# A change to a kernel

A Trainium2 kernel in raw Bass. Each change is traced through the code before it is run; then its result is given, and at the end why.

## The inputs

From the reference program:

~~~python
D_MODEL = 1024
BATCH = 1
SEQ = 512
DEPTH = 2
GRID_W = 64
CTX_LEN = 256
POOL_WINDOWS = (2, 4, 8, 16)
POOL_GROUPS = len(POOL_WINDOWS)
POOL_DIM = D_MODEL // 4
POOL_GROUP_DIM = POOL_DIM // POOL_GROUPS
HG_HEADS = 4
HG_DK = 128
HG_DV = (D_MODEL // 4) // HG_HEADS
HG_QK = HG_HEADS * HG_DK
HG_V = HG_HEADS * HG_DV
HG_CHUNK = 64
MLA_HEADS = 8
MLA_NOPE = 64
MLA_ROPE = 32
MLA_V = (D_MODEL // 2) // MLA_HEADS
MLA_Q_LORA = D_MODEL // 4
MLA_KV_LORA = D_MODEL // 8
MLA_QK = MLA_NOPE + MLA_ROPE
MLA_SCALE = MLA_QK ** -0.5
ROPE_BASE = 10000.0
Q_BLOCK = 128
MIX_DIM = POOL_DIM + HG_V + MLA_HEADS * MLA_V
COL_WIDTHS = (POOL_DIM, HG_QK, HG_QK, HG_QK, HG_V, HG_V, MLA_Q_LORA, MLA_KV_LORA, MLA_ROPE)
IN_DIM = sum(COL_WIDTHS)
COL_SPLITS = tuple(int(s) for s in np.cumsum(COL_WIDTHS)[:-1])
N_GROUPS = 4
EXPERTS_PER_GROUP = 8
N_EXPERTS = N_GROUPS * EXPERTS_PER_GROUP
TOP_K = 2
D_EXPERT = D_MODEL // 2
MOE_BLOCK = 128
ALPHA = (2 * DEPTH) ** 0.25
EPS = 1e-6
~~~

## The kernel

This version passes the check below. Parts that the changes do not touch are left out, as marked.

~~~python
from contextlib import ExitStack
import numpy as np
import concourse.bass as bass
from concourse import mybir
F32 = mybir.dt.float32
U8 = mybir.dt.uint8
U32 = mybir.dt.uint32
I32 = mybir.dt.int32
ALU = mybir.AluOpType
ACT = mybir.ActivationFunctionType
AX = mybir.AxisListType
P = 128
D = 1024
DC = D // P
SEQ, CTX, DEPTH = 512, 256, 2
LT, CT = SEQ // P, CTX // P
NT = LT + CT
WINDOWS = (2, 4, 8, 16)
HEADS_G, DV_G = 4, 64
HEADS_A, NOPE, ROPE, DV_A = 8, 64, 32, 64
# ... lines 21 to 23 left out
NG, EPG, NE = 4, 8, 32
# ... lines 25 to 28 left out
LEVELS = (64, 32, 16, 8, 4, 2, 1)
MAXB = 44
SURE_BLOCKS = 2 * LT
ROWS_PER_LAYER = (NT, LT)
# ... lines 33 to 41 left out
def shape_constants():
# ... lines 43 to 67 left out
    masks = np.stack([a for x in m for a in (x, x.T)], 1).astype(np.float32).reshape(P, -1)
# ... lines 69 to 81 left out
        self.sem, self.name, self.book, self.count = sem, name, book, 0
    def tick(self, key=None, by=1):
        self.count += by
        self.book[self.name, key] = self.count
        return self.sem, by
    def at(self, key=None):
        return self.sem, self.book.get((self.name, key), 1)
    def last(self):
        return self.sem, self.count
class LoopSignal(Signal):
# ... lines 92 to 97 left out
    def before(self, key, i):
# ... lines 99 to 104 left out
class Kernel:
# ... lines 106 to 109 left out
        self.feat = sb("feat", DC * NT * P)
        self.w = sb("w", 24576)
        self.tok = sb("tok", NT * TOKW)
        self.scr = sb("scr", 6144)
        self.const = sb("const", CONSTW)
        self.masks = sb("masks", 2 * len(LEVELS) * P, U8)
# ... lines 116 to 123 left out
        self.routei = sb("routei", 256, U32)
# ... lines 125 to 130 left out
    def sig(self, name, kind=Signal):
        if name not in self.signals:
            self.signals[name] = kind(self.ctx.enter_context(self.nc.semaphore(name)), name, self.book)
        return self.signals[name]
    def c(self, name):
        o, n = CONST[name]
        return self.const[:, o:o + n]
    def open_slot(self, pe, key):
        n = len(self.slots)
        self.slots.append(key)
        self.book["slot", key] = n % 4
        if n >= 4:
            self.wait_read(pe, self.slots[n - 4])
        return self.slot(key)
    def wait_read(self, pe, key):
        for who in ("psum_read_by_scalar", "psum_read_by_vector"):
            if (who, key) in self.book:
                pe.wait_ge(*self.sig(who).at(key))
    def slot(self, key):
        s = self.book.get(("slot", key), 0)
        return self.psum[:, s * 1024:(s + 1) * 1024]
    def full(self, key):
        return self.sig("psum_full").at(key)
# ... lines 154 to 176 left out
    def choices(self, n):
        return self.feat[:, n * 192:(n + 1) * 192].rearrange("p (t e) -> p t e", t=NT)
# ... lines 179 to 190 left out
TURNS = ((4, 5, 0, 1, 2, 3), (5, 4, 3, 2, 1, 0))
RING_MOD, RING_IN, RING_OUT, RING_N = 0, 12, 18, 20
RING_EARLY = 4
MOD_DURING = [[(_l, n) for n in range(RING_EARLY, RING_IN)] + [(_l + 1, n) for n in range(RING_EARLY) if _l + 1 < DEPTH]
              for _l in range(DEPTH)]
MOD_ORDER = [(0, n) for n in range(RING_EARLY)] + sum(MOD_DURING, [])
RING_ORDER = [(0, n) for n in range(RING_EARLY)]
for _l in range(DEPTH):
# ... lines 199 to 204 stand in the diff
        return MOD_DURING[l][len(MOD_LEVELS[l]) * hd + MOD_LEVELS[l].index(level)]
    return None
def mod_before(item, n=1):
    place = MOD_ORDER.index(item) - n
    return MOD_ORDER[place] if place >= 0 else None
# ... lines 210 to 219 left out
def sync_program(k, sp):
    io, nc = k.io, k.nc
    first = k.sig("first_loads")
    sp.dma_start(k.const[:, :], io["shape_const"]).then_inc(*first.tick("const", 16))
    for s, name in enumerate(("c", "c_ctx")):
        src = io[name] if s else io[name][0, :]
        sp.dma_start(k.cvec[:, :].rearrange("p (c s) -> p c s", s=2)[:, :, s], src.rearrange("(c p) -> p c", p=P),
                     allow_slow_non_contiguous=True).then_inc(*first.tick("c", 16))
    sp.dma_start(k.scr[:, 3072:3072 + 2 * len(LEVELS) * P], io["shape_masks"]).then_inc(*first.tick("masks", 16))
    ring_in = [k.sig("ring0_loaded"), k.sig("ring1_loaded")]
    x_in = k.sig("x_loaded")
    def load_ring(l, n):
        place = RING_ORDER.index((l, n))
        if l and n in (RING_IN, RING_IN + 1):
            sp.wait_ge(*k.sig("moe_done").at(l - 1))
        elif place >= 2:
            sp.wait_ge(*k.full(last_reader(*RING_ORDER[place - 2])))
        if n < RING_IN:
            src, a, w = io["w_mod"][l], 512 * n, 512
        elif n < RING_OUT:
            src, (a, w) = io["w_in"][l], IN_SLICES[n - RING_IN]
        else:
            src, a, w = io["w_out"][l], 512 * (n - RING_OUT), 512
        sp.dma_start(k.ring(n, w), src.rearrange("(c p) n -> p c n", p=P)[:, :, a:a + w]) \
          .then_inc(*ring_in[n % 2].tick((l, n), 16))
    for l in range(DEPTH):
# ... lines 246 to 258 left out
        for item in MOD_DURING[l]:
# ... lines 260 to 267 left out
        rows = k.sig("norm_rows_loaded")
# ... lines 269 to 282 left out
def matmuls(pe, out, pairs):
    for n, (a, b) in enumerate(pairs):
        ins = pe.matmul(out, a, b, start=(n == 0), stop=(n == len(pairs) - 1))
    return ins
def tensor_program(k, pe):
    full = k.sig("psum_full")
    ident = k.c("ident")
    ring_in = [k.sig("ring0_loaded"), k.sig("ring1_loaded")]
    pe.wait_ge(*k.sig("first_loads").at("masks"))
    for l in range(DEPTH):
        T = ROWS_PER_LAYER[l]
# ... lines 294 to 344 left out
        for j in range(2):
# ... lines 346 to 352 left out
            ins.then_inc(*full.tick(("poolout", l, j)))
# ... lines 354 to 364 left out
        for n in range(T + 2):
# ... lines 366 to 374 left out
            if n >= 2:
# ... lines 376 to 379 left out
                for c in range(DC):
                    ins = pe.transpose(ps[:, c * P:(c + 1) * P], z[:, c * P:(c + 1) * P], ident)
                ins.then_inc(*full.tick(("h2", l, t)))
                ps = k.open_slot(pe, ("logit", l, t))
                k.wait_read(pe, ("h2", l, t))
                h2t = k.w[:, 22528 + (t % 2) * D:22528 + (t % 2 + 1) * D].rearrange("p (c t) -> p c t", c=DC)
                rw = k.router_w()
                ins = matmuls(pe, ps[:, 0:36], [(h2t[:, c, :], rw[:, c, :]) for c in range(DC)])
# ... lines 388 to 397 stand in the diff
        hot, own = (k.scr[:, o:o + 2 * NT * w].rearrange("p (n r) -> p n r", r=w) for o, w in ((0, P), (2688, MAXB)))
        ins = matmuls(pe, ps[:, 0:MAXB], [(hot[:, NT * j + t, :], own[:, NT * j + t, :]) for j in range(2) for t in range(T)])
        ins.then_inc(*full.tick(("rows", l)))
        moe_tensor(k, pe, l)
def tensor_mod(k, pe, l, n):
    pe.wait_ge(*k.sig("ring%d_loaded" % (n % 2)).at((l, n)))
    w, ps = k.ring(n), k.open_slot(pe, ("mod", l, n))
    cv = k.cvec[:, :].rearrange("p (c s) -> p c s", s=2)
    matmuls(pe, ps[0:2, 0:512], [(cv[:, c, :], w[:, c, :]) for c in range(DC)]).then_inc(*k.sig("psum_full").tick(("mod", l, n)))
def tensor_mod_columns(k, pe, l, n):
    ps = k.open_slot(pe, ("modcol", l, n))
    k.wait_read(pe, ("mod", l, n))
    for j in range(4):
        ins = pe.transpose(ps[:, 2 * j:2 * j + 2], k.mod_row(n)[:, j * P:(j + 1) * P], k.c("ident")[0:2, 0:2])
    ins.then_inc(*k.sig("psum_full").tick(("modcol", l, n)))
# ... lines 413 to 417 left out
def tensor_hgrn(k, pe, l):
    full, ident, T = k.sig("psum_full"), k.c("ident"), ROWS_PER_LAYER[l]
    dring = lambda n: k.scr[:, (n % RING_D) * 768:(n % RING_D + 1) * 768].rearrange("p (c t) -> p c t", c=NT)
    kt = k.feat[:, 3072:3840].rearrange("p (c t) -> p c t", c=NT)
    st = k.feat[:, 3840:4608].rearrange("p (d c e) -> p d c e", d=2, c=NT)
    qd = k.feat[:, 4608:6144].rearrange("p (d c t) -> p d c t", d=2, c=NT)
# ... lines 424 to 457 stand in the diff
        for c in range(T):
            terms = [(at[:, c, :], v[:, c, 64 * hd:64 * hd + 64])]
            for dr in range(2):
                n = TURNS[dr].index(c)
# ... lines 462 to 467 stand in the diff
        if t == 0:
            pe.wait_ge(*k.sig("readout_ready").at(l))
        for j in range(2):
            ins = pe.transpose(ps[:, j * P:(j + 1) * P], k.tokv(C_P, C_P + 256)[:, t, j * P:(j + 1) * P], ident)
        ins.then_inc(*full.tick(("readout", l, t)))
def tensor_attention(k, pe, l):
    full, ident, T = k.sig("psum_full"), k.c("ident"), ROWS_PER_LAYER[l]
# ... lines 475 to 478 left out
    for t in range(NT):
        ps = k.open_slot(pe, ("latent", l, t))
# ... lines 481 to 485 left out
        pe.transpose(ps[:, 2 * P:3 * P], ckv[:, t, :], ident).then_inc(*full.tick(("latent", l, t)))
    pe.wait_ge(*k.sig("mla_weights_loaded").at(l))
    qt = k.scr[:, 0:768].rearrange("p (h n) -> p h n", h=HEADS_A)
    kt = k.scr[:, 768:1536].rearrange("p (h n) -> p h n", h=HEADS_A)
# ... lines 490 to 497 left out
        ps = k.open_slot(pe, ("kv", l, t))
# ... lines 499 to 502 left out
        for name, src, ok in (("qT", qt, t < T), ("kT", kt, True)):
# ... lines 504 to 540 left out
        ps = k.open_slot(pe, ("mixed", l, t))
# ... lines 542 to 553 left out
SM_END, SM_SS, SM_RS, SM_LS, SM_QS, SM_MAX, SM_SUM, SM_INV = 0, 48, 72, 96, 120, 134, 138, 142
def scalar_program(k, act):
    nc = k.nc
    step = k.sig("scalar_step")
    read = k.sig("psum_read_by_scalar")
    def link(ins):
        ins.then_inc(*step.tick())
        act.wait_ge(*step.last())
    eps = k.c("eps")
    def rstd(key, out, log, src, scale=1.0):
        act.wait_ge(*k.sig("variance_ready").at(key))
        link(act.activation(log, src, ACT.Ln, bias=eps, scale=scale))
# ... lines 566 to 570 left out
    for l in range(DEPTH):
        T = ROWS_PER_LAYER[l]
# ... lines 573 to 619 left out
        for j in range(2):
            act.wait_ge(*k.full(("poolout", l, j)))
            act.activation(k.feat_c(j, 0, tcols), k.slot(("poolout", l, j))[:, 0:tcols], ACT.Identity, scale=col(K_PS + j)) \
               .then_inc(*read.tick(("poolout", l, j)))
# ... lines 624 to 643 left out
        act.activation(k.feat[:, 672:672 + 4 * T], k.feat[:, 672:672 + 4 * T], ACT.Exp).then_inc(*k.sig("group_exp").tick(l))
        act.wait_ge(*k.sig("second_minus_first").at(l))
        act.activation(k.feat[:, 1160:1160 + T], k.feat[:, 1160:1160 + T], ACT.Exp).then_inc(*k.sig("second_exp").tick(l))
# ... lines 647 to 650 left out
def scalar_mod(k, act, l, n):
    act.wait_ge(*k.full(("mod", l, n)))
    if n % 2 and (l, n) in MOD_DURING[0][:2] + MOD_DURING[1][:2]:
        u = [(l, n) in items for items in MOD_DURING].index(True)
        act.wait_ge(*k.sig("gate_silu").at((u, ROWS_PER_LAYER[u] - 1)))
    if mod_before((l, n), 2):
        act.wait_ge(*k.full(("modcol",) + mod_before((l, n), 2)))
    act.copy(k.mod_row(n), k.slot(("mod", l, n))[0:2, 0:512]).then_inc(*k.sig("psum_read_by_scalar").tick(("mod", l, n)))
def h2_copy(k, act, l, t, read):
    act.wait_ge(*k.full(("h2", l, t)))
    if t >= 2:
# ... lines 662 to 673 stand in the diff
    dring = lambda n: k.scr[:, (n % RING_D) * 768:(n % RING_D + 1) * 768].rearrange("p (c t) -> p c t", c=NT)
    xf, xb = k.prefix(0), k.prefix(1)
    kt = k.feat[:, 3072:3840]
    act.wait_ge(*k.sig("head_done").at((l, 2, HEADS_G - 1)))
# ... lines 678 to 690 stand in the diff
            src = d[:, 0:c, :]
        act.activation(d[:, 0:c, :], src, ACT.Exp).then_inc(*k.sig("decay_ready").tick((l, hd, m)))
    def keys(hd, dr):
        act.wait_ge(*k.full(("keys", l, hd, dr)))
# ... lines 695 to 715 stand in the diff
    col = lambda n: k.cols[:, 32 * l + n:32 * l + n + 1]
    lat = k.latent()
    rstd(("cq", l), k.small[:, SM_RS:SM_RS + T], k.small[:, SM_LS:SM_LS + T], k.small[:, SM_QS:SM_QS + T], 1.0 / 256)
    rstd(("ckv", l), k.small[:, SM_RS + 6:SM_RS + 12], k.small[:, SM_LS + 6:SM_LS + 12], k.small[:, SM_QS + 6:SM_QS + 12], 1.0 / 128)
    for t in range(NT):
        key = ("latent", l, t)
# ... lines 722 to 734 left out
        key = ("kv", l, t)
# ... lines 736 to 742 left out
        key = ("kT", l, t)
# ... lines 744 to 765 left out
        key = ("mixed", l, t)
# ... lines 767 to 769 left out
def vector_program(k, dve):
    step = k.sig("vector_step")
    read = k.sig("psum_read_by_vector")
    def link(ins):
        ins.then_inc(*step.tick())
        dve.wait_ge(*step.last())
# ... lines 776 to 793 left out
    for l in range(DEPTH):
        T = ROWS_PER_LAYER[l]
# ... lines 796 to 802 left out
        for dr in range(2):
# ... lines 804 to 850 left out
                    ins = dve.tensor_tensor_scan(k.prefix(s - 1)[:, hd, c, 1:P + 1], k.c("ones"), tmp(2, w)[:, c * P:(c + 1) * P], 0.0, ALU.mult, ALU.add)
# ... lines 852 to 877 left out
        for n in range(T + 1):
# ... lines 879 to 887 left out
            if n:
# ... lines 889 to 891 left out
                dve.tensor_tensor(k.x[:, t, :], k.x[:, t, :], k.row(R_LN2B), ALU.add).then_inc(*k.sig("x_ready").tick((l, t)))
        dve.wait_ge(*k.sig("x_ready").at((l, T - 1)))
def vector_mod(k, dve, l, n):
    key, m, read = ("modcol", l, n), k.mod(l), k.sig("psum_read_by_vector")
    dve.wait_ge(*k.full(key))
    b = k.bmod[:, 48 * l + 4 * n:48 * l + 4 * n + 4].unsqueeze(2).to_broadcast([P, 4, 2])
    dve.tensor_tensor(m[:, 4 * n:4 * n + 4, :], k.slot(key)[:, 0:8].rearrange("p (j s) -> p j s", s=2), b, ALU.add) \
       .then_inc(*read.tick(key))
    for last, v, name in ((RING_EARLY - 1, SC1, "early"), (RING_IN - 1, SC2, "late")):
        if n == last:
            dve.wait_ge(*read.at(key))
            dve.tensor_scalar(m[:, v * DC:(v + 1) * DC, :], m[:, v * DC:(v + 1) * DC, :], 1.0, None, ALU.add) \
               .then_inc(*k.sig("mod_ready").tick((l, name)))
def lower_bound(k, dve, l, link):
    if l == 0:
# ... lines 907 to 911 left out
        dve.tensor_tensor(e1, lg[:, 1, :], mx, ALU.subtract).then_inc(*k.sig("bound_gap").tick())
# ... lines 913 to 923 left out
def halves(ap, h):
    return ap.rearrange("p c (b t) -> p c b t", t=2 * h)
def vector_hgrn(k, dve, l, link):
    T = ROWS_PER_LAYER[l]
    read = k.sig("psum_read_by_vector")
    dring = lambda n: k.scr[:, (n % RING_D) * 768:(n % RING_D + 1) * 768].rearrange("p (c t) -> p c t", c=NT)
    st = k.feat[:, 3840:4608].rearrange("p (d c e) -> p d c e", d=2, c=NT)
    qd = k.feat[:, 4608:6144].rearrange("p (d c t) -> p d c t", d=2, c=NT)
    at = k.feat[:, 1536:2304].rearrange("p (c t) -> p c t", c=NT)
    arrays = [k.hg(n).rearrange("p h (c t) -> p h c t", c=NT) for n in range(3)]
    ends = k.small[:, SM_END:SM_END + 48].rearrange("p (d h c) -> p d h c", d=2, h=HEADS_G)
# ... lines 935 to 983 stand in the diff
    small = k.small
    dve.wait_ge(*k.sig("readout_ready").at(l))
    for o, w, n, key in ((C_CQ, 256, T, "cq"), (C_CKV, 128, NT, "ckv")):
# ... lines 987 to 990 left out
        dve.tensor_reduce(small[:, s:s + n], sq, AX.X, ALU.add).then_inc(*k.sig("variance_ready").tick((key, l)))
    for o, w, n, key in ((C_CQ, 256, T, "cq"), (C_CKV, 128, NT, "ckv")):
# ... lines 993 to 995 left out
        ins = dve.tensor_tensor(v, v, small[:, r:r + n].unsqueeze(2).to_broadcast([P, n, w]), ALU.mult)
# ... lines 997 to 1009 left out
    qt, kt = (k.scr[:, o:o + 768].rearrange("p (h n) -> p h n", h=HEADS_A) for o in (0, 768))
    for t in range(NT):
# ... lines 1012 to 1020 left out
        dve.tensor_copy(kt[:, :, NOPE:QK], kr.to_broadcast([P, HEADS_A, ROPE])).then_inc(*k.sig("k_roped").tick((l, t)))
# ... lines 1022 to 1052 left out
def vector_post_mixer(k, dve, l, link, statistics, normalise):
    T = ROWS_PER_LAYER[l]
    read = k.sig("psum_read_by_vector")
# ... lines 1056 to 1058 left out
        key = ("logit", l, t)
# ... lines 1060 to 1064 left out
        key = ("out", l, t)
# ... lines 1066 to 1077 left out
    def modulated(t):
# ... lines 1079 to 1083 left out
        dve.tensor_tensor(z(t), z(t), k.row(R_SH2C if ctx(t) else R_SH2L), ALU.add).then_inc(*k.sig("h2_ready").tick((l, t)))
# ... lines 1085 to 1093 left out
RI_SLOT, RI_TABLE, RI_TURNS, RI_ROWS, RI_NOW = 96, 112, 156, 160, 208
BIG = 1e30
def vector_route(k, dve, l, link):
    T = ROWS_PER_LAYER[l]
    read = k.sig("psum_read_by_vector")
    f, ri = k.feat, k.routei
# ... lines 1100 to 1103 left out
    gi, ei = (ri[:, o:o + 48].rearrange("p (t n) -> p t n", t=NT)[:, 0:T, :] for o in (0, 48))
# ... lines 1105 to 1107 left out
    total, e2, inv = f[:, 1152:1152 + T], f[:, 1160:1160 + T], f[:, 1168:1168 + T]
    nb, pend, base = f[:, 1184:1216], f[:, 1216:1248], f[:, 1248:1280]
    place, prod = (f[:, o:o + 192].rearrange("p (t e) -> p t e", t=NT)[:, 0:T, :] for o in (1280, 1472))
    rows = f[:, 1664:1664 + 2 * NT]
# ... lines 1112 to 1117 stand in the diff
        ins = dve.max(gm[:, t, :], gl[:, t, :])
    link(ins)
    dve.tensor_tensor(eg, lg[:, :, 0:NG], gm[:, :, 0:1].to_broadcast([P, T, NG]), ALU.subtract).then_inc(*k.sig("group_logits_ready").tick(l))
    for t in range(T):
        ins = dve.max_index(gi[:, t, :], gm[:, t, :], gl[:, t, :])
    link(ins)
    link(dve.tensor_copy(gf, gi[:, :, 0]))
    link(dve.tensor_tensor(mg, iota[:, 0:NG].unsqueeze(1).to_broadcast([P, T, NG]), gf.unsqueeze(2).to_broadcast([P, T, NG]), ALU.is_equal))
# ... lines 1126 to 1130 left out
        ins = dve.max(ev[:, t, :], le[:, t, :])
    link(ins)
    dve.tensor_tensor(e2, ev[:, :, 1], ev[:, :, 0], ALU.subtract).then_inc(*k.sig("second_minus_first").tick(l))
    for t in range(T):
        ins = dve.max_index(ei[:, t, :], ev[:, t, :], le[:, t, :])
# ... lines 1136 to 1138 left out
        ins = dve.tensor_tensor(k.choices(j)[:, 0:T, :], iota.unsqueeze(1).to_broadcast([P, T, NE]), ef[:, :, j:j + 1].to_broadcast([P, T, NE]), ALU.is_equal)
    link(ins)
    dve.tensor_tensor(k.choices(2)[:, 0:T, :], k.choices(0)[:, 0:T, :], k.choices(1)[:, 0:T, :], ALU.add).then_inc(*k.sig("choices_ready").tick(l))
    dve.wait_ge(*k.sig("group_exp").at(l))
    link(dve.tensor_reduce(total, eg, AX.X, ALU.add))
    dve.wait_ge(*k.sig("second_exp").at(l))
    link(dve.tensor_scalar(inv, e2, 1.0, None, ALU.add))
    link(dve.tensor_tensor(inv, inv, total, ALU.mult))
    link(dve.reciprocal(k.gates[:, 0:T], inv))
# ... lines 1148 to 1167 stand in the diff
    link(dve.tensor_reduce(by, cmp, AX.X, ALU.add))
    link(dve.tensor_scalar(by, by, float(NE - 1), None, ALU.min))
    dve.tensor_copy(ri[:, RI_TABLE:RI_TABLE + MAXB], by)
# ... lines 1171 to 1176 stand in the diff
    row = s[:, 3264:3264 + 2 * NT]
    for j in range(2):
        a = slice(NT * j, NT * j + T)
        link(dve.tensor_tensor(past[:, a, :], rows[:, a].unsqueeze(2).to_broadcast([P, T, MAXB]),
                               k.c("begin").unsqueeze(1).to_broadcast([P, T, MAXB]), ALU.subtract))
        link(dve.tensor_scalar(own[:, a, :], past[:, a, :], -0.5, None, ALU.is_gt))
        link(dve.scalar_tensor_tensor(inside[:, a, :], past[:, a, :], float(P), own[:, a, :], ALU.is_lt, ALU.mult))
        dve.tensor_tensor(own[:, a, :], inside[:, a, :], k.c("token")[:, 0:T].unsqueeze(2).to_broadcast([P, T, MAXB]), ALU.mult)
        link(dve.tensor_tensor(past[:, a, :], inside[:, a, :], past[:, a, :], ALU.mult))
        link(dve.tensor_reduce(row[:, a], past[:, a, :], AX.X, ALU.add))
        ins = dve.tensor_tensor(hot[:, a, :], k.c("iota").unsqueeze(1).to_broadcast([P, T, P]), row[:, a].unsqueeze(2).to_broadcast([P, T, P]), ALU.is_equal)
    ins.then_inc(*k.sig("row_hots_ready").tick(l))
    dve.wait_ge(*k.full(("rows", l)))
    dve.tensor_copy(ri[:, RI_ROWS:RI_ROWS + MAXB], k.slot(("rows", l))[:, 0:MAXB]).then_inc(*read.tick(("rows", l)))
def pool_program(k, pool):
# ... lines 1192 to 1194 left out
    def link(ins):
        ins.then_inc(*step.tick())
        pool.wait_ge(*step.last())
    def col(dst, src):
        pool.dma_start(dst, src, allow_slow_non_contiguous=True)
    def pool_weights(l):
        pool.dma_start(k.poolw().rearrange("p (g d) -> p g d", g=4), io["pool_w"][l].rearrange("g c d -> c g d")).then_inc(*cols_in.tick(l, 16))
    for l in range(DEPTH):
        c = lambda o, n: k.cols[:, 32 * l + o:32 * l + o + n]
        for dst, src in ((k.bmod[:, 48 * l:48 * l + 48], io["b_mod"][l].rearrange("(j p) -> p j", p=P)),
# ... lines 1205 to 1209 left out
            pool.dma_start(dst, src, allow_slow_non_contiguous=True).then_inc(*cols_in.tick(0, 16))
# ... lines 1211 to 1214 left out
    pool.dma_start(k.y_dram.rearrange("(b p) d -> p b d", p=P)[:, SURE_BLOCKS:MAXB, :],
                   k.tok[:, 0:D].unsqueeze(1).to_broadcast([P, MAXB - SURE_BLOCKS, D])).then_inc(*k.sig("y_cleared").tick(None, 16))
    for l in range(DEPTH):
        T = ROWS_PER_LAYER[l]
        if l:
            pool.wait_ge(*k.sig("moe_done").at(l - 1))
            pool_weights(l)
        gap = k.sig("gap_ready")
        dring = lambda n: k.scr[:, (n % RING_D) * 768:(n % RING_D + 1) * 768].rearrange("p (c t) -> p c t", c=NT)
# ... lines 1224 to 1235 stand in the diff
                elif m == 3:
                    ins = pool.tensor_tensor(d[:, 0:T, :], xb[:, 0:T, P:P + 1].to_broadcast([P, T, P]), xb[:, 0:T, 0:P], ALU.subtract)
                else:
                    h, dr = LEVELS[(m - 4) // 2], m % 2
                    x = halves(xb[:, 0:T, 0:P] if dr else xf[:, 0:T, 1:P + 1], h)
                    e = halves(d[:, 0:T, :], h)
                    mid = x[:, :, :, h - 1 + dr:h + dr]
# ... lines 1243 to 1250 left out
        pool.wait_ge(*k.sig("psum_read_by_vector").at(("rows", l)))
# ... lines 1252 to 1266 left out
def moe_sync(k, sp, l):
    io = k.io
    T = ROWS_PER_LAYER[l]
    pe = lsig(k, "moe_tensor", l)
    gu, dn = ([lsig(k, "%s_loaded%d_" % (n, p), l) for p in range(2)] for n in ("gate_up", "down"))
    sp.wait_ge(*k.sig("table_ready").at(l))
    sp.wait_ge(*k.full(("rank", l)))
    for p in range(2):
        sp.wait_ge(*k.sig("h2_stored%d" % p).at((l, T - 2 + (T + p) % 2)))
        sp.sem_inc(gu[p].sem, gu[p].per())
# ... lines 1277 to 1284 stand in the diff
        for p, e in enumerate(expert):
            sp.wait_ge(*pe.before(("down", p), i))
            sp.dma_start(wbuf(k, p, 2), io["expert_w2"][l, bass.ds(e, 1)].rearrange("e (p c) n -> p (e c n)", p=P)).then_inc(*dn[p].tick(None, 16))
    for s in gu + dn:
        s.close()
    if l == DEPTH - 1:
        for t in range(LT):
            sp.wait_ge(*k.sig("x_ready").at((l, t)))
            sp.dma_start(io["out"][0, t * P:(t + 1) * P, :], k.x[:, t, :]).then_inc(*k.sig("out_stored").tick("all", 16))
def moe_pool(k, pool, l):
    T = ROWS_PER_LAYER[l]
# ... lines 1296 to 1300 left out
    with pool.Fori(0, turns) as i:
        for p in range(2):
            idx = k.routei[:, RI_NOW + p:RI_NOW + p + 1]
            pool.wait_ge(*pe.before(("x", p), i))
            pool.tensor_copy(idx, k.routei[:, bass.ds(i * 2 + (RI_ROWS + p), 1)]).then_inc(*now.tick(p))
# ... lines 1306 to 1316 left out
    for t in range(T):
        if t >= 2:
            pool.wait_ge(*k.sig("y_used").at((l, t - 2)))
        for j in range(2):
            i = RI_SLOT + NT * j + t
            n = 2 * (t % 2) + j
            pool.indirect_dma_start(k.feat[:, n * D:(n + 1) * D], None, k.y_dram,
                                    bass.IndirectOffsetOnAxis(ap=k.routei[:, i:i + 1], axis=0)).then_inc(*k.sig("y_gathered%d" % (t % 2)).tick((l, t), 16))
def moe_tensor(k, pe, l):
    ident = k.c("ident")
    sig, act, dve = (lsig(k, n, l) for n in ("moe_tensor", "moe_scalar", "moe_vector"))
    gu, dn = ([lsig(k, "%s_loaded%d_" % (n, p), l) for p in range(2)] for n in ("gate_up", "down"))
    xin = [lsig(k, "rows_gathered%d_" % p, l) for p in range(2)]
    slot = lambda n: k.psum[:, n * 1024:(n + 1) * 1024]
    for key in k.slots[-4:]:
        k.wait_read(pe, key)
    pe.wait_ge(*k.sig("table_ready").at(l))
# ... lines 1334 to 1340 stand in the diff
            else:
                for who in (act, dve):
                    pe.wait_ge(*who.before(("y", 0), i))
            x = k.feat[:, X_ROWS[p]:X_ROWS[p] + D].rearrange("p (q c) -> p c q", c=DC)
# ... lines 1345 to 1350 stand in the diff
            pe.wait_ge(*dve.before(("hidden", p), i))
            if p == 0:
                for who in (act, dve):
                    pe.wait_ge(*who.before(("y", 1), i))
            xt = k.feat[:, X_T[p]:X_T[p] + D].rearrange("p (c t) -> p c t", c=DC)
# ... lines 1356 to 1361 stand in the diff
            hid = k.scr[:, HID[p]:HID[p] + DE].rearrange("p (q c) -> p c q", c=EC)
            for c in range(EC):
                ins = pe.transpose(slot(0)[:, p * 512 + c * P:p * 512 + (c + 1) * P], hid[:, c, :], ident)
# ... lines 1365 to 1383 left out
def moe_scalar(k, act, l):
    sig, pe, dve = (lsig(k, n, l) for n in ("moe_scalar", "moe_tensor", "moe_vector"))
    stored = [lsig(k, "y_stored%d_" % p, l) for p in range(2)]
    slot = lambda n: k.psum[:, n * 1024:(n + 1) * 1024]
# ... lines 1388 to 1392 left out
    with act.Fori(0, turns) as i:
        for p in range(2):
            act.wait_ge(*pe.now(("x", p), i))
            act.wait_ge(*pe.before(("gate_up", p), i))
            act.copy(k.feat[:, X_T[p]:X_T[p] + D], slot(X_SLOT[p])).then_inc(*sig.tick(("x_t", p)))
        for p in range(2):
            act.wait_ge(*pe.now(("gate_up", p), i))
            act.wait_ge(*dve.before(("hidden", p), i))
            act.activation(k.scr[:, GATE_EXP[p]:GATE_EXP[p] + DE], slot(1 + p)[:, 0:DE], ACT.Exp, scale=-1.0).then_inc(*sig.tick(("exp", p)))
# ... lines 1402 to 1412 left out
    sig, pe, act = (lsig(k, n, l) for n in ("moe_vector", "moe_tensor", "moe_scalar"))
    stored = [lsig(k, "y_stored%d_" % p, l) for p in range(2)]
    slot = lambda n: k.psum[:, n * 1024:(n + 1) * 1024]
# ... lines 1416 to 1463 left out
_INS = ["x", "c", "ctx", "c_ctx", "w_mod", "b_mod", "w_in", "pool_w", "pool_scale", "hg_lb_logits", "hg_norm_g",
        "mla_q_norm_g", "mla_w_uq", "mla_kv_norm_g", "mla_w_ukv", "w_out", "ln1_g", "ln1_b", "ln2_g", "ln2_b",
        "router_group_w", "router_group_b", "router_expert_w", "router_expert_b", "expert_w1", "expert_w3", "expert_w2"]
def kernel(**inputs):
    import concourse.bacc as bacc
    from concourse.bass_utils import run_bass_kernel_spmd
    const, masks, bands = shape_constants()
    arrays = {"in_" + n: np.ascontiguousarray(inputs[n]) for n in _INS}
    arrays.update(shape_const=const, shape_masks=masks, shape_bands=bands)
    book = {}
    for _ in range(2):
        nc = bacc.Bacc("TRN2", target_bir_lowering=False, num_devices=1)
        io = {n.removeprefix("in_"): nc.dram_tensor(n, a.shape, mybir.dt.from_np(a.dtype), kind="ExternalInput").ap()
              for n, a in arrays.items()}
        io["out"] = nc.dram_tensor("out", (1, SEQ, D), F32, kind="ExternalOutput").ap()
# ... lines 1479 to 1481 left out
~~~

## The check

Each version is built for the chip and then run in the instruction-level simulator with its race detector on. The run must end, and the outputs must be finite and agree with the reference within bounds. A version can fail by a data race, a semaphore race, a deadlock, NaN or inf, wrong values, a read of memory that it has not written, or a refusal by the build. The simulator fills memory that was never written with NaN and refuses most reads of bytes that still belong to an earlier tile.

## Change 1, to the kernel above

~~~diff
--- before.py
+++ after.py
@@ -199,6 +199,11 @@
     RING_ORDER += [(_l, n) for n in range(RING_IN, RING_OUT)] + MOD_DURING[_l] + [(_l, n) for n in range(RING_OUT, RING_N)]
 MOD_LEVELS = ((2, 7, 12), (3, 10))
 RING_PAST_BANDS = 4
+HG_ORDER = (4, 5, 6, 0, 7, 1, 8, 2, 9, 3) + tuple(range(10, 18))
+HG_ITEMS = [(_h, _m) for _h in range(HEADS_G) for _m in HG_ORDER]
+LEVEL_LAG = 2
+KEY_LAG = 3
+HG_LATE = 1
 RING_D = 7
 def mod_item(l, hd, level):
     if level in MOD_LEVELS[l]:
@@ -388,10 +393,9 @@
                 ins.then_inc(*full.tick(("logit", l, t)))
         ps = k.open_slot(pe, ("rank", l))
         pe.wait_ge(*k.sig("choices_ready").at(l))
-        ch = k.choices(2)
-        for t in range(T):
-            ins = matmuls(pe, ps[:, t * 32:t * 32 + 32], [(k.c("ones"), ch[:, s, :]) for s in range(t)] + [(k.c("before"), ch[:, t, :])])
-        ins = matmuls(pe, ps[:, 512:544], [(k.c("ones"), ch[:, s, :]) for s in range(T)])
+        both = k.feat[:, 384:384 + T * NE]
+        pe.matmul(ps[:, 0:T * NE], k.c("before"), both, start=True, stop=True)
+        ins = pe.matmul(ps[:, 512:512 + T * NE], k.c("ones"), both, start=True, stop=True)
         ins.then_inc(*full.tick(("rank", l)))
         ps = k.open_slot(pe, ("rows", l))
         pe.wait_ge(*k.sig("row_hots_ready").at(l))
@@ -424,34 +428,7 @@
     at = k.feat[:, 1536:2304].rearrange("p (c t) -> p c t", c=NT)
     q, kf, kb = (k.hg(n).rearrange("p h (c t) -> p h c t", c=NT) for n in range(3))
     v = k.tokv(C_V, C_V + 256)
-    for hd in range(HEADS_G):
-        for dr in range(2):
-            ps = k.open_slot(pe, ("keys", l, hd, dr))
-            pe.wait_ge(*k.sig("decayed").at((l, hd, dr)))
-            for c in range(NT):
-                ins = pe.transpose(ps[:, c * P:(c + 1) * P], dring(hd * 18 + dr)[:, c, :], ident)
-            ins.then_inc(*full.tick(("keys", l, hd, dr)))
-            ps = k.open_slot(pe, ("adds", l, hd, dr))
-            k.wait_read(pe, ("keys", l, hd, dr))
-            for c in range(NT):
-                ins = matmuls(pe, ps[:, c * 64:(c + 1) * 64], [(kt[:, c, :], v[:, c, 64 * hd:64 * hd + 64])])
-            ins.then_inc(*full.tick(("adds", l, hd, dr)))
-        ps = k.open_slot(pe, ("diag", l, hd))
-        for c in range(T):
-            ins = matmuls(pe, ps[:, c * P:(c + 1) * P], [(kf[:, hd, c, :], q[:, hd, c, :]), (kb[:, hd, c, :], q[:, hd, c, :])])
-        ins.then_inc(*full.tick(("diag", l, hd)))
-        for m in range(2 * len(LEVELS)):
-            ps = k.open_slot(pe, ("level", l, hd, m))
-            pe.wait_ge(*k.sig("decayed").at((l, hd, 4 + m)))
-            dz = dring(hd * 18 + 4 + m)
-            for c in range(T):
-                ins = pe.matmul(ps[:, c * P:(c + 1) * P], dz[:, c, :], dz[:, c, :], start=True, stop=True)
-            ins.then_inc(*full.tick(("level", l, hd, m)))
-            item = mod_item(l, hd, m)
-            if item:
-                if item != MOD_DURING[l][0]:
-                    tensor_mod_columns(k, pe, *mod_before(item))
-                tensor_mod(k, pe, *item)
+    def output(hd):
         ps = k.open_slot(pe, ("hgout", l, hd))
         k.wait_read(pe, ("adds", l, hd, 1))
         k.wait_read(pe, ("level", l, hd, 2 * len(LEVELS) - 1))
@@ -462,6 +439,42 @@
                 terms += [(qd[:, dr, c, :], st[:, dr, n, :])] if n else []
             ins = matmuls(pe, ps[:, c * 64:(c + 1) * 64], terms)
         ins.then_inc(*full.tick(("hgout", l, hd)))
+    for n, (hd, m) in enumerate(HG_ITEMS):
+        place = n % len(HG_ORDER)
+        if place == 0:
+            ps = k.open_slot(pe, ("diag", l, hd))
+            for c in range(T):
+                ins = matmuls(pe, ps[:, c * P:(c + 1) * P], [(kf[:, hd, c, :], q[:, hd, c, :]), (kb[:, hd, c, :], q[:, hd, c, :])])
+            ins.then_inc(*full.tick(("diag", l, hd)))
+        if m < 2:
+            ps = k.open_slot(pe, ("keys", l, hd, m))
+            pe.wait_ge(*k.sig("decayed").at((l, hd, m)))
+            for c in range(NT):
+                ins = pe.transpose(ps[:, c * P:(c + 1) * P], dring(n)[:, c, :], ident)
+            ins.then_inc(*full.tick(("keys", l, hd, m)))
+        elif m >= 4:
+            level = m - 4
+            ps = k.open_slot(pe, ("level", l, hd, level))
+            pe.wait_ge(*k.sig("decayed").at((l, hd, m)))
+            dz = dring(n)
+            for c in range(T):
+                ins = pe.matmul(ps[:, c * P:(c + 1) * P], dz[:, c, :], dz[:, c, :], start=True, stop=True)
+            ins.then_inc(*full.tick(("level", l, hd, level)))
+            item = mod_item(l, hd, level)
+            if item:
+                if item != MOD_DURING[l][0]:
+                    tensor_mod_columns(k, pe, *mod_before(item))
+                tensor_mod(k, pe, *item)
+        if place >= KEY_LAG and HG_ORDER[place - KEY_LAG] < 2:
+            dr = HG_ORDER[place - KEY_LAG]
+            ps = k.open_slot(pe, ("adds", l, hd, dr))
+            k.wait_read(pe, ("keys", l, hd, dr))
+            for c in range(NT):
+                ins = matmuls(pe, ps[:, c * 64:(c + 1) * 64], [(kt[:, c, :], v[:, c, 64 * hd:64 * hd + 64])])
+            ins.then_inc(*full.tick(("adds", l, hd, dr)))
+        if hd and place == HG_LATE:
+            output(hd - 1)
+    output(HEADS_G - 1)
     tensor_mod_columns(k, pe, *MOD_DURING[l][-1])
     for t in range(T):
         ps = k.open_slot(pe, ("readout", l, t))
@@ -662,12 +675,17 @@
         act.wait_ge(*k.full(("logit", l, t - 2)))
     act.copy(k.w[:, 22528 + (t % 2) * D:22528 + (t % 2 + 1) * D], k.slot(("h2", l, t))).then_inc(*read.tick(("h2", l, t)))
 def decay_end(k, l, n):
-    hd, m = divmod(n, 18)
+    hd, m = HG_ITEMS[n]
     if m < 2:
         return k.full(("keys", l, hd, m))
     if m < 4:
         return k.sig("decayed").at((l, hd, m))
     return k.full(("level", l, hd, m - 4))
+def wait_decay_room(k, eng, l, n):
+    if n >= RING_D:
+        eng.wait_ge(*decay_end(k, l, n - RING_D))
+    elif n >= RING_PAST_BANDS:
+        eng.wait_ge(*k.full(("pool", l, 3)))
 def scalar_hgrn(k, act, l, link):
     T = ROWS_PER_LAYER[l]
     read = k.sig("psum_read_by_scalar")
@@ -678,13 +696,12 @@
     for dr, x in enumerate((xf, xb)):
         ins = act.activation(k.small[:, SM_END + 24 * dr:SM_END + 24 * dr + 24].rearrange("p (h c) -> p h c", h=HEADS_G), x[:, :, :, P], ACT.Exp)
     ins.then_inc(*k.sig("ends_ready").tick(l))
-    def exp(hd, m):
-        n = hd * 18 + m
+    def exp(n):
+        hd, m = HG_ITEMS[n]
         d = dring(n)
         c = NT if m < 2 else T
         if m in (1, 2):
-            if n >= RING_D:
-                act.wait_ge(*decay_end(k, l, n - RING_D))
+            wait_decay_room(k, act, l, n)
             src = xb[:, hd, 0:c, 0:P] if m == 1 else xf[:, hd, 0:c, 1:P + 1]
         else:
             act.wait_ge(*k.sig("gap_ready").at((l, hd, m)))
@@ -695,21 +712,21 @@
         if hd or dr:
             act.wait_ge(*k.full(("adds", l, hd - (dr == 0), 1 - dr)))
         act.copy(kt, k.slot(("keys", l, hd, dr))[:, 0:768]).then_inc(*read.tick(("keys", l, hd, dr)))
-    for hd in range(HEADS_G):
-        exp(hd, 0)
-        exp(hd, 1)
-        exp(hd, 2)
-        keys(hd, 0)
-        exp(hd, 3)
-        keys(hd, 1)
-        for m in range(4, 18):
-            exp(hd, m)
-            for level in MOD_LEVELS[l]:
-                if m - 4 == min(level + 2, 13):
-                    scalar_mod(k, act, *mod_item(l, hd, level))
+    def output(hd):
         act.wait_ge(*k.full(("hgout", l, hd)))
         act.copy(k.tokv(64 * hd, 64 * hd + 64)[:, 0:T, :], k.slot(("hgout", l, hd))[:, 0:T * 64].rearrange("p (t n) -> p t n", t=T)) \
            .then_inc(*read.tick(("hgout", l, hd)))
+    for n, (hd, m) in enumerate(HG_ITEMS):
+        place = n % len(HG_ORDER)
+        exp(n)
+        for level in MOD_LEVELS[l]:
+            if m - 4 == min(level + 1, 13):
+                scalar_mod(k, act, *mod_item(l, hd, level))
+        if place >= KEY_LAG and HG_ORDER[place - KEY_LAG] < 2:
+            keys(hd, HG_ORDER[place - KEY_LAG])
+        if hd and place == HG_LATE + 1:
+            output(hd - 1)
+    output(HEADS_G - 1)
 def scalar_attention(k, act, l, rstd):
     T = ROWS_PER_LAYER[l]
     read = k.sig("psum_read_by_scalar")
@@ -935,49 +952,64 @@
     masks = k.masks[:, :].rearrange("p (m t) -> p m t", t=P)
     decayed = k.sig("decayed")
     dve.wait_ge(*k.sig("ends_ready").at(l))
-    for hd in range(HEADS_G):
-        q, kf, kb = (a[:, hd] for a in arrays)
-        for m, (src, out) in enumerate(((kf, None), (kb, None), (q, qd[:, 0]), (q, qd[:, 1]))):
-            d = dring(hd * 18 + m)
-            c = NT if m < 2 else T
+    def states(hd, dr):
+        key = ("adds", l, hd, dr)
+        dve.wait_ge(*k.full(key))
+        for n in range(NT - 1):
+            c = TURNS[dr][n]
+            add = k.slot(key)[:, c * 64:(c + 1) * 64]
+            if n == 0:
+                if hd:
+                    dve.wait_ge(*k.full(("hgout", l, hd - 1)))
+                ins = dve.tensor_copy(st[:, dr, 1, :], add)
+            else:
+                ins = dve.scalar_tensor_tensor(st[:, dr, n + 1, :], st[:, dr, n, :], ends[:, dr, hd, c:c + 1], add, ALU.mult, ALU.add)
+            if n < NT - 2:
+                link(ins)
+        ins.then_inc(*read.tick(key))
+    def products(n):
+        hd, m = HG_ITEMS[n]
+        level = m - 4
+        if level == 0:
+            key = ("diag", l, hd)
+            dve.wait_ge(*k.full(key))
+            if hd:
+                dve.wait_ge(*k.full(("hgout", l, hd - 1)))
+            dve.tensor_copy(at[:, 0:T, :], k.slot(key)[:, 0:T * P].rearrange("p (c t) -> p c t", c=T)).then_inc(*read.tick(key))
+        key = ("level", l, hd, level)
+        dve.wait_ge(*k.full(key))
+        dve.wait_ge(*read.at(("level", l, hd, level - 1) if level else ("diag", l, hd)))
+        dve.copy_predicated(at[:, 0:T, :], masks[:, level, :].unsqueeze(1).to_broadcast([P, T, P]),
+                            k.slot(key)[:, 0:T * P].rearrange("p (c t) -> p c t", c=T)).then_inc(*read.tick(key))
+        item = mod_item(l, hd, level)
+        if item and item != MOD_DURING[l][0]:
+            vector_mod(k, dve, *mod_before(item))
+    for n in range(len(HG_ITEMS) + LEVEL_LAG):
+        if n < len(HG_ITEMS):
+            hd, m = HG_ITEMS[n]
+            q, kf, kb = (a[:, hd] for a in arrays)
+            d = dring(n)
             dve.wait_ge(*k.sig("decay_ready").at((l, hd, m)))
-            if m == 2:
-                dve.wait_ge(*k.full(("hgout", l, hd - 1) if hd else ("poolout", l, 1)))
-            dve.tensor_tensor((d if out is None else out)[:, 0:c, :], d[:, 0:c, :], src[:, 0:c, :], ALU.mult).then_inc(*decayed.tick((l, hd, m)))
-        for dr in range(2):
-            key = ("adds", l, hd, dr)
-            dve.wait_ge(*k.full(key))
-            for n in range(NT - 1):
-                c = TURNS[dr][n]
-                add = k.slot(key)[:, c * 64:(c + 1) * 64]
-                if n == 0:
-                    ins = dve.tensor_copy(st[:, dr, 1, :], add)
-                else:
-                    ins = dve.scalar_tensor_tensor(st[:, dr, n + 1, :], st[:, dr, n, :], ends[:, dr, hd, c:c + 1], add, ALU.mult, ALU.add)
-                if n < NT - 2:
-                    link(ins)
-            ins.then_inc(*read.tick(key))
-        key = ("diag", l, hd)
-        dve.wait_ge(*k.full(key))
-        dve.tensor_copy(at[:, 0:T, :], k.slot(key)[:, 0:T * P].rearrange("p (c t) -> p c t", c=T)).then_inc(*read.tick(key))
-        for m in range(2 * len(LEVELS) + 1):
-            if m < 2 * len(LEVELS):
-                h, dr = LEVELS[m // 2], m % 2
-                d = halves(dring(hd * 18 + 4 + m)[:, 0:T, :], h)
+            if m < 4:
+                src, out = ((kf, d), (kb, d), (q, qd[:, 0]), (q, qd[:, 1]))[m]
+                c = NT if m < 2 else T
+                if m == 2:
+                    dve.wait_ge(*k.full(("hgout", l, hd - 1) if hd else ("poolout", l, 1)))
+                dve.tensor_tensor(out[:, 0:c, :], d[:, 0:c, :], src[:, 0:c, :], ALU.mult).then_inc(*decayed.tick((l, hd, m)))
+            else:
+                h, dr = LEVELS[(m - 4) // 2], m % 2
+                d = halves(d[:, 0:T, :], h)
                 first, second = (kf, q) if dr == 0 else (q, kb)
-                dve.wait_ge(*k.sig("decay_ready").at((l, hd, 4 + m)))
                 dve.tensor_tensor(d[:, :, :, 0:h], d[:, :, :, 0:h], halves(first[:, 0:T, :], h)[:, :, :, 0:h], ALU.mult)
                 dve.tensor_tensor(d[:, :, :, h:2 * h], d[:, :, :, h:2 * h], halves(second[:, 0:T, :], h)[:, :, :, h:2 * h], ALU.mult) \
-                   .then_inc(*decayed.tick((l, hd, 4 + m)))
-            if m:
-                key = ("level", l, hd, m - 1)
-                dve.wait_ge(*k.full(key))
-                dve.wait_ge(*read.at(("level", l, hd, m - 2) if m > 1 else ("diag", l, hd)))
-                dve.copy_predicated(at[:, 0:T, :], masks[:, m - 1, :].unsqueeze(1).to_broadcast([P, T, P]),
-                                    k.slot(key)[:, 0:T * P].rearrange("p (c t) -> p c t", c=T)).then_inc(*read.tick(key))
-                item = mod_item(l, hd, m - 1)
-                if item and item != MOD_DURING[l][0]:
-                    vector_mod(k, dve, *mod_before(item))
+                   .then_inc(*decayed.tick((l, hd, m)))
+        if n >= LEVEL_LAG:
+            hd, m = HG_ITEMS[n - LEVEL_LAG]
+            if m >= 4:
+                products(n - LEVEL_LAG)
+            place = (n - LEVEL_LAG) % len(HG_ORDER)
+            if place >= KEY_LAG and HG_ORDER[place - KEY_LAG] < 2:
+                states(hd, HG_ORDER[place - KEY_LAG])
 def vector_attention(k, dve, l, link):
     T = ROWS_PER_LAYER[l]
     read = k.sig("psum_read_by_vector")
@@ -1112,6 +1144,8 @@
     lg = k.logits[:, :].rearrange("p (t n) -> p t n", t=NT)[:, 0:T, :]
     iota = k.c("iota")[:, 0:NE]
     dve.wait_ge(*read.at(("logit", l, T - 1)))
+    ahead = k.scr[:, 3328:3328 + (NT + 1) * NE].rearrange("p (t e) -> p t e", e=NE)
+    dve.memset(ahead[:, 0, :], 0.0)
     dve.memset(gl[:, :, NG:8], -BIG)
     link(dve.tensor_copy(gl[:, :, 0:NG], lg[:, :, 0:NG]))
     for t in range(T):
@@ -1148,20 +1182,14 @@
     dve.tensor_tensor(k.gates[:, NT:NT + T], k.gates[:, 0:T], e2, ALU.mult)
     key = ("rank", l)
     dve.wait_ge(*k.full(key))
-    rank, count = k.slot(key)[:, 0:T * 32].rearrange("p (t e) -> p t e", t=T), k.slot(key)[:, 512:544]
+    rank, counts = (k.slot(key)[:, o:o + T * NE].rearrange("p (t e) -> p t e", t=T) for o in (0, 512))
+    for t in range(T):
+        link(dve.tensor_tensor(ahead[:, t + 1, :], ahead[:, t, :], counts[:, t, :], ALU.add))
+    count = ahead[:, T, :]
     link(dve.tensor_scalar(nb, count, 0.0, None, ALU.is_gt))
     for n in range(1, T):
         link(dve.scalar_tensor_tensor(nb, count, float(P * n), nb, ALU.is_gt, ALU.add))
     link(dve.tensor_tensor_scan(pend, k.c("ones")[:, 0:NE], nb, 0.0, ALU.mult, ALU.add))
-    link(dve.tensor_tensor(base, pend, nb, ALU.subtract))
-    link(dve.tensor_scalar(base, base, float(P), None, ALU.mult))
-    dve.tensor_tensor(place, rank, base.unsqueeze(1).to_broadcast([P, T, NE]), ALU.add).then_inc(*read.tick(key))
-    dve.wait_ge(*read.at(key))
-    for j in range(2):
-        link(dve.tensor_tensor(prod, k.choices(j)[:, 0:T, :], place, ALU.mult))
-        link(dve.tensor_reduce(rows[:, NT * j:NT * j + T], prod, AX.X, ALU.add))
-        ins = dve.tensor_copy(ri[:, RI_SLOT + NT * j:RI_SLOT + NT * j + T], rows[:, NT * j:NT * j + T])
-    link(ins)
     cmp = f[:, 2048:2048 + MAXB * NE].rearrange("p (b e) -> p b e", b=MAXB)
     by, tn, tc = f[:, 1700:1700 + MAXB], f[:, 1760:1784], f[:, 1784:1785]
     link(dve.tensor_tensor(cmp, pend.unsqueeze(1).to_broadcast([P, MAXB, NE]), k.c("block").unsqueeze(2).to_broadcast([P, MAXB, NE]), ALU.is_le))
@@ -1171,6 +1199,16 @@
     link(dve.tensor_scalar(tn, k.c("pairs"), pend[:, NE - 1:NE], None, ALU.is_lt))
     link(dve.tensor_reduce(tc, tn, AX.X, ALU.add))
     dve.tensor_copy(ri[:, RI_TURNS:RI_TURNS + 1], tc).then_inc(*k.sig("table_ready").tick(l))
+    link(dve.tensor_tensor(base, pend, nb, ALU.subtract))
+    link(dve.tensor_scalar(base, base, float(P), None, ALU.mult))
+    link(dve.tensor_tensor(place, ahead[:, 0:T, :], base.unsqueeze(1).to_broadcast([P, T, NE]), ALU.add))
+    dve.tensor_tensor(place, rank, place, ALU.add).then_inc(*read.tick(key))
+    dve.wait_ge(*read.at(key))
+    for j in range(2):
+        link(dve.tensor_tensor(prod, k.choices(j)[:, 0:T, :], place, ALU.mult))
+        link(dve.tensor_reduce(rows[:, NT * j:NT * j + T], prod, AX.X, ALU.add))
+        ins = dve.tensor_copy(ri[:, RI_SLOT + NT * j:RI_SLOT + NT * j + T], rows[:, NT * j:NT * j + T])
+    link(ins)
     s = k.scr
     hot = s[:, 0:2 * NT * P].rearrange("p (n r) -> p n r", r=P)
     past, inside, own = (s[:, o:o + 2 * NT * MAXB].rearrange("p (n b) -> p n b", b=MAXB) for o in (1536, 2112, 2688))
@@ -1224,12 +1262,10 @@
         pool.wait_ge(*k.sig("head_done").at((l, 2, HEADS_G - 1)))
         for hd in range(HEADS_G):
             xf, xb = (k.prefix(dr)[:, hd] for dr in range(2))
-            for m in (0, 3) + tuple(range(4, 18)):
-                n = hd * 18 + m
-                if n >= RING_D:
-                    pool.wait_ge(*decay_end(k, l, n - RING_D))
-                elif n >= RING_PAST_BANDS:
-                    pool.wait_ge(*k.full(("pool", l, 3)))
+            for n, (hd_, m) in enumerate(HG_ITEMS):
+                if hd_ != hd or m in (1, 2):
+                    continue
+                wait_decay_room(k, pool, l, n)
                 d = dring(n)
                 if m == 0:
                     ins = pool.tensor_tensor(d, xf[:, :, P:P + 1].to_broadcast([P, NT, P]), xf[:, :, 1:P + 1], ALU.subtract)
@@ -1277,8 +1313,10 @@
         sp.sem_inc(dn[p].sem, dn[p].per())
     turns = block_turns(k, sp, l)
     with sp.Fori(0, turns) as i:
-        expert = [sp.value_load(k.routei[0:1, bass.ds(i * 2 + (RI_TABLE + p), 1)], min_val=0, max_val=NE - 1) for p in range(2)]
-        for p, e in enumerate(expert):
+        expert = []
+        for p in range(2):
+            expert.append(sp.value_load(k.routei[0:1, bass.ds(i * 2 + (RI_TABLE + p), 1)], min_val=0, max_val=NE - 1))
+            e = expert[p]
             sp.wait_ge(*pe.before(("gate_up", p), i))
             for which, name in ((0, "expert_w1"), (1, "expert_w3")):
                 sp.dma_start(wbuf(k, p, which), io[name][l, bass.ds(e, 1)].rearrange("e (p c) n -> p (e c n)", p=P)).then_inc(*gu[p].tick(None, 16))
@@ -1334,7 +1372,7 @@
     pe.sem_inc(sig.sem, sig.per())
     turns = block_turns(k, pe, l)
     with pe.Fori(0, turns) as i:
-        for p in range(2):
+        def rows_transposed(p):
             pe.wait_ge(*xin[p].now(None, i))
             if p == 0:
                 pe.wait_ge(*dve.before(("hid_t", 1), i))
@@ -1345,6 +1383,7 @@
             for c in range(DC):
                 ins = pe.transpose(slot(X_SLOT[p])[:, c * P:(c + 1) * P], x[:, c, :], ident)
             ins.then_inc(*sig.tick(("x", p)))
+        rows_transposed(0)
         for p in range(2):
             pe.wait_ge(*act.now(("x_t", p), i))
             pe.wait_ge(*gu[p].now(None, i))
@@ -1356,6 +1395,8 @@
             for which in range(2):
                 w = wbuf(k, p, which).rearrange("p (c n) -> p c n", c=DC)
                 ins = matmuls(pe, slot(1 + p)[:, which * 512:which * 512 + 512], [(xt[:, c, :], w[:, c, :]) for c in range(DC)])
+                if (p, which) == (0, 0):
+                    rows_transposed(1)
             ins.then_inc(*sig.tick(("gate_up", p)))
         def hidden_transposed(p):
             pe.wait_ge(*dve.now(("hidden", p), i))
~~~

### Trace

1. Hunks in order.
   - New constants `HG_ORDER`, `HG_ITEMS`, `LEVEL_LAG`, `KEY_LAG`, `HG_LATE`.
   - Rank matmuls become two, over `feat[:, 384:384+T*NE]`, into PSUM columns 0 and 512 of a slot.
   - `tensor_hgrn` walks items. `diag` comes first, `adds` three places after its keys, `hgout` one head late.
   - `decay_end` is indexed by item, and a shared `wait_decay_room` appears.
   - `scalar_hgrn` walks items. `scalar_mod` is at level+1, `keys` lags 3, output is at place 2.
   - `vector_hgrn` walks items with lag 2.
   - `vector_route` adds `ahead` in `scr[:, 3328:3552]`; slot numbers are computed after `table_ready`.
   - Pool follows the item order.
   - `moe_sync` interleaves its `value_load`. `moe_tensor` moves the second x transpose between the two matmul groups of p=0.

2. Order table. Places 0 to 17 hold m = 4,5,6,0,7,1,8,2,9,3,10..17: 10+8 = 18 values, each once, 72 items. Levels still rise monotonically, so `read.at(("level", l, hd, level - 1) ...)` names the copy just before, and mask order is unchanged.

3. Ring room. Seven slots of 768 reach 5376 of 6144. Items 0..3 (m=4,5,6,0) are written by Pool after `head_done`. Items 4..6 wait for `("pool", l, 3)`. Item 5 is m=1, written by Scalar, and `wait_decay_room` now gives Scalar that wait. Item 7 (m=2) waits for `decay_end(0)`, the full of level 0; item 16 waits for `decayed` of m=3, whose only reader is Vector. Item 71 waits for item 64. For the other m Scalar waits for `gap_ready`, which Pool ticks after its room wait. No slot is overwritten early.

4. Slot cycle, layer 0, from head 0 into head 1. PE opens L12, modcol, mod, L13, diag', L0', L1', hgout0, L2', modcol', mod', keys0', L3', keys1', L4', adds0', L5', adds1', L6', L7'. Each waits for the read four back.
   - diag' needs L12 read: Vector trip 18, after the product of item 18, whose room is L7 full. Met.
   - hgout0 needs L13 read: `products(17)` at trip 19. Met by then.
   - L2' needs diag' read: trip 20, which also waits for hgout0 full, already issued.
   - mod' needs L1' read at trip 21. keys0' needs hgout0 read: Scalar at place 2, after `exp(20)`. L3' needs L2' read at trip 22, after the product of item 22.
   - L4' needs mod' read: `scalar_mod` at m=7, place 4. adds0' needs keys0' read: Scalar place 6.
   - L7' needs adds0' read: `states` at trip 26. The mod after it needs adds1' read, trip 28, while L7' itself needs the product of trip 29; PE reaches both.

5. Same question for layer 1, levels (3, 10). Around place 5: keys0', L3', modcol, mod, keys1'. keys1' needs keys0' read, which Scalar does only at place 6. Does that close a cycle? Scalar's `exp(24)` waits for a gap whose room is level 13 of the old head, and `scalar_mod` at m=8 waits for mod full, issued before keys1'. Mod needs L2' read at trip 22. So keys(0) is reached without keys1', and the chain moves. L10's mod needs L8 read at trip 30; L11 needs L9 read at 31. No deadlock in either layer.

6. `scalar_mod` triggers once per level: layer 0 at m=7, 12, 17; layer 1 at m=8, 15. Negative `m - 4` matches nothing.

7. Buffers across heads. `hgout` reads `at`, `st`, `qd`. Next-head writes of `at` and `st` and the m=2 write of `qd` wait for `("hgout", l, hd - 1)`; the m=3 write follows m=2 in Vector's queue. Is `qd` complete when `hgout` reads it? The last level's `decayed` comes after m=3 at place 9. `kt` is guarded by the `adds` wait in `keys`.

8. Removed order in head 0: `at` is now written at trip 2, before the `("poolout", l, 1)` wait at m=2. It waits for `("diag", l, 0)` full. That is the same semaphore, ticked later by PE, and the Trainium skill (TensorE page) says matmuls complete in program order, so poolout is covered provided it is issued before `tensor_hgrn`. Scalar's earlier work is ordered by `decay_ready`.

9. `diag` of head 0 is now PE's first hgrn work. Before, `decayed` waits preceded it; now only `open_slot` does. Who orders the `q`, `kf`, `kb` writes before it? The slot four back would be a `pool` slot if nothing else is opened, and its reader and the waits before `poolout` are in left-out lines. If Vector reads those slots after its head work, or the poolout input is produced after it, the access is ordered. The printed lines neither close nor break this; it stays the main open risk.

10. Rank. `both` is contiguous; 192 columns at 0 and 192 at 512 lie in separate 2 KiB banks, each a single start/stop group. `before` gives the rank within a tile and `ones` the tile counts. `ahead[t+1] = ahead[t] + counts[t]`, each linked, and `ahead[:, T]` is the old count. `place` = rank + ahead + base equals the old value. One PSUM input per instruction, legal.

11. `ahead` spans 3328..3552. `own` ends at 2688+528 = 3216 and `row` at 3276, so neither overlaps. The memset of `ahead[:, 0]` is early, after the last logit read; whether an h2 store still reads there depends on left-out placement of `z`, and nothing printed places it in those bytes.

12. `table_ready` now precedes `RI_SLOT`. Sync uses only table and turns and loads `w`; its h2t readers finished before rank. Pool starts after `("rows", l)` was read, behind the linked slot copies. `base` reads `pend`, `nb` at 1184..1248, untouched by `cmp` at 2048, `by` at 1700 or `tn` at 1760. The wait in `moe_tensor` for the rank read is still ticked.

13. MoE. `rows_transposed(1)` keeps its waits for `xin[1]` and for y 0 of the previous trip. Scalar does x_t 0, then x_t 1, then the gate exp; PE ticks x 0, x 1, gate_up 0, the same order. The inner `ins` is local, so the gate_up tick stays on the last matmul. For p=0 the second `value_load` merely follows the first DMAs, with the same index.

14. Weighing: slot order, ring reuse and arithmetic all close. The riskiest new access is the unguarded `diag` of head 0, ordered only through `open_slot` and earlier PE waits; next is the early `ahead` memset. No printed line shows a fault, so a pass is the forecast, with a data race as the alternative.

Verdict before the run: it passes the check (chance of passing: 70 in 100).

### Result

The version passed the check.

## Why change 1 passed

A near version deadlocked:

~~~text
DeadlockException: Deadlock detected!
simulate(): machine quiescent with 17 timeline(s) still parked — deadlock:
  core 0 I-11069: parked on SemWait { wait: SyncWait { sync_type: semaphore, id: 100, ant_name: Some("psum_full"), wait_mode: sem_ge_imm, wait_value: Some(59), wait_reg: None }, receive_overhead_ns: 35 }
  core 0 I-11640: parked on SemWait { wait: SyncWait { sync_type: semaphore, id: 100, ant_name: Some("psum_full"), wait_mode: sem_ge_imm, wait_value: Some(66), wait_reg: None }, receive_overhead_ns: 0 }
[cut]
~~~

From that version to this one (the hunks that bear on the fault; 8 others are left out):

~~~diff
--- before.py
+++ after.py
@@ -203,4 +203,5 @@
 HG_ITEMS = [(_h, _m) for _h in range(HEADS_G) for _m in HG_ORDER]
 LEVEL_LAG = 2
+KEY_LAG = 3
 HG_LATE = 1
 RING_D = 7
@@ -466,6 +466,6 @@
                     tensor_mod_columns(k, pe, *mod_before(item))
                 tensor_mod(k, pe, *item)
-        if place and HG_ORDER[place - 1] < 2:
-            dr = HG_ORDER[place - 1]
+        if place >= KEY_LAG and HG_ORDER[place - KEY_LAG] < 2:
+            dr = HG_ORDER[place - KEY_LAG]
             ps = k.open_slot(pe, ("adds", l, hd, dr))
             k.wait_read(pe, ("keys", l, hd, dr))
@@ -720,9 +720,9 @@
         place = n % len(HG_ORDER)
         exp(n)
-        if place and HG_ORDER[place - 1] < 2:
-            keys(hd, HG_ORDER[place - 1])
         for level in MOD_LEVELS[l]:
-            if m - 4 == min(level + 2, 13):
+            if m - 4 == min(level + 1, 13):
                 scalar_mod(k, act, *mod_item(l, hd, level))
+        if place >= KEY_LAG and HG_ORDER[place - KEY_LAG] < 2:
+            keys(hd, HG_ORDER[place - KEY_LAG])
         if hd and place == HG_LATE + 1:
             output(hd - 1)
@@ -1009,6 +1009,6 @@
                 products(n - LEVEL_LAG)
             place = (n - LEVEL_LAG) % len(HG_ORDER)
-            if place and HG_ORDER[place - 1] < 2:
-                states(hd, HG_ORDER[place - 1])
+            if place >= KEY_LAG and HG_ORDER[place - KEY_LAG] < 2:
+                states(hd, HG_ORDER[place - KEY_LAG])
 def vector_attention(k, dve, l, link):
     T = ROWS_PER_LAYER[l]
~~~

The easiest place to break is the slot cycle in head 0 of layer 0. `open_slot` makes each slot wait for the read of the key four places back.

In the near version PE opens diag, L0, L1, L2, mod, keys0, L3, adds0, keys1. So keys1 needs the read of mod. Scalar reads mod at `level + 2`, which is m=8 at place 6, but there `keys(hd, HG_ORDER[place - 1])` comes first and waits for keys1 to be full. Each waits for the other.

The message fits. If 59 is keys1, the next fulls are L4, adds1, L5, L6, L7, modcol and mod, so that second mod is 66. Scalar (or Pool, for `decay_end` of item 5) would be parked at 59, and the ring loads on Sync at 66. This pairing is likely, since the message does not name the waiters.

In the passing version `min(level + 1, 13)` puts `scalar_mod` at m=7, place 4, ahead of keys0 (place 6) and keys1 (place 8). With `KEY_LAG = 3` PE opens adds0 only after L4, so keys1 needs L2's read and L4 needs mod's, and both come in time. The deciding rule comes from the code: `open_slot`'s four-slot reuse, plus each engine's program order.

On a chip. No chip run of this version is shown, and a pass in the simulator leaves that open.

The trace in hindsight. Step 4 decided it, with "`scalar_mod` at m=7, place 4" ahead of "keys0' ... Scalar place 6". It walked head 1, however. Head 0, where the near version likely stopped, was not walked; there the key four back from keys1 is L2, where in head 1 it is modcol'.

Step 5 is false in "L10's mod needs L8 read at trip 30; L11 needs L9 read at 31". In head 1 those levels are items 30 and 31, and with `LEVEL_LAG = 2` their products run at trips 32 and 33. No cycle follows.

Step 9 (head 0's diag) rested on left-out lines, as did step 11's doubt about the early `ahead` memset. The pass settles both for the simulator's race detector only.

To carry over. When work is reordered over a rotating set of PSUM slots, list for each opened slot the key four back, and check that the engine reading that key does not first wait for the new slot to fill. Do this separately for the first head, whose neighbours differ.
